# A change to a kernel

A Trainium2 kernel in raw Bass. Each change is traced through the code before it is run; then its result is given, and at the end why.

## The inputs

From the reference program:

~~~python
D_MODEL = 1024
BATCH = 1
SEQ = 256
DEPTH = 1
RET_HEADS = 4
RET_DK = 128
RET_DV = 256
RET_CHUNK = 128
ROPE_BASE = 10000.0
MOBA_HEADS = 8
MOBA_DH = 64
MOBA_BLOCK = 256
MOBA_TOPK = 3
MOBA_QBLOCK = 64
FFN_HIDDEN = ((8 * D_MODEL + 3 * 256 - 1) // (3 * 256)) * 256
RET_QK = RET_HEADS * RET_DK
RET_V = RET_HEADS * RET_DV
MOBA_W = MOBA_HEADS * MOBA_DH
IN_SPLITS = (RET_QK, RET_QK, RET_V, RET_V, MOBA_W, MOBA_W, MOBA_W, D_MODEL, D_MODEL)
IN_COLS = sum(IN_SPLITS)
RMS_EPS = 1e-6
GN_EPS = 1e-5
NEG = -1e30
DEPTH_2 = 2
N_A = DEPTH_2 // 2
N_B = DEPTH_2 - N_A
PLE_DIM = 256
FOX_HEADS = 16
FOX_HEAD_DIM = D_MODEL // FOX_HEADS
FOX_IN = 3 * D_MODEL + FOX_HEADS
FOX_GATE_BIAS = 3.0
MLA_HEADS = 16
QK_NOPE_DIM = 128
QK_ROPE_DIM = 64
V_HEAD_DIM = 128
Q_LORA_RANK = 384
KV_LORA_RANK = 256
ROPE_THETA = 10000.0
D_FF = 2816
BLOCK_Q = 128
LN_EPS = 1e-5
ALPHA = (2 * DEPTH_2) ** 0.25
BETA = (8 * DEPTH_2) ** -0.25
_drawn_inputs = setup_inputs
def setup_inputs(seed=0):
    out = dict(first_inputs(seed))
    for name, value in second_inputs(seed + 1).items():
        if name != "x":
            out[name + "_2"] = value
    return out
def setup_inputs(seed=0):
    import zlib
    import numpy as np
    out = dict(_drawn_inputs(seed))
    spreads = {}
    factors = {'norm1_w': 3.536,
     'q_norm_w': 8.0,
     'k_norm_w': 8.0,
     'norm2_w': 4.273,
     'ple_b_gate_2': 8.0,
     'fox_b_f_2': 44.36,
     'mla_q_norm_2': 8.0,
     'kv_norm_2': 8.0}
    for name, (base, spread) in spreads.items():
        noise = np.random.default_rng([zlib.crc32(name.encode()), seed]).standard_normal(out[name].shape)
        drawn = base * np.exp(spread * noise) if base else spread * noise
        out[name] = __import__('jax').numpy.asarray(drawn.astype(out[name].dtype))
    for name, factor in factors.items():
        out[name] = (out[name] * factor).astype(out[name].dtype)
    return out
~~~

## The kernel

This version passes the check below. Parts that the changes do not touch are left out, as marked.

~~~python
from contextlib import ExitStack
import math
import numpy as np
import concourse.bass as bass
from concourse import mybir
P = 128
T = 2
S = T * P
D = 1024
KD = D // P
CH = 512
RING = 3
HRING = 4
UNIT = 2048
# ... lines 15 to 17 left out
RET_H, RET_DK, RET_DV = 4, 128, 256
# ... lines 19 to 57 left out
    cols = [np.concatenate([m.transpose(1, 0, 2).reshape(S, -1).T] * (2 * P // ROPE_D), 0) for m in (cos, sin)]
# ... lines 59 to 73 left out
    def chunks(stage, m, k, c0, count, n=CH, per=4, first=0):
# ... lines 75 to 101 left out
    for k0 in (0, 4):
# ... lines 103 to 120 left out
    for k0 in (0, 4):
        dense("mla_oa0", w["mla_w_o"], k0, 4, 0, CH)
    for k0 in (0, 4):
        dense("mla_oa1", w["mla_w_o"], k0, 4, CH, CH)
    for k0 in (8, 12):
# ... lines 126 to 131 left out
def build(nc, dram, marks):
# ... lines 133 to 135 left out
    slots, before = [], []
    for u, unit in enumerate(units):
        last = [max((v for v in range(u) if slots[v] == s), default=-1) for s in range(HRING)]
        late = unit[3] is None and u - unit_at[unit[0]][0] >= 5
# ... lines 140 to 151 left out
    with ExitStack() as ctx:
        def sb(name, cols, dt=F32):
            return ctx.enter_context(nc.sbuf_tensor(name, [P, cols], dt))
        sems = {}
        def sem(name):
            sems[name] = ctx.enter_context(nc.semaphore(name))
            return sems[name]
        w_raw = [sb(f"w_raw{s}", UNIT) for s in range(RING)]
        w_hi = [sb(f"w_hi{s}", UNIT, F32R) for s in range(HRING)]
        w_lo = [sb(f"w_lo{s}", UNIT, F32R) for s in range(HRING)]
        x = sb("x", T * D)[:, :].rearrange("p (t n) -> p t n", t=T)
        xT = sb("xT", 16 * 2 * S, F32R)[:, :].rearrange("p (k a n) -> p k a n", k=16, a=2)
        xTh, xTl = xT[:, :, 0], xT[:, :, 1]
# ... lines 165 to 172 left out
        tanh = sb("tanh", T * CH)[:, :].rearrange("p (t n) -> p t n", t=T)
        gb = sb("gb", 2 * D)[:, :].rearrange("p (a n) -> p a n", a=2)
# ... lines 175 to 182 left out
        stats = sb("stats", 64)[:, :]
        row_sum = sb("row_sum", 2 * T)[:, :]
        neg_mean, sq_sum, std, rstd = (sb(n, T)[:, :] for n in ("neg_mean", "sq_sum", "std", "rstd"))
        unused = sb("unused", 1)[:, :]
        eps = sb("eps", 2)[:, :]
        squares = sb("squares", D)[:, :]
# ... lines 189 to 194 stand in the diff
        ARENA = 13824
        arena = sb("arena", ARENA)[:, :]
        class Carve:
# ... lines 198 to 207 left out
        pT = common.tiles(2, 384)
# ... lines 209 to 217 left out
        rv = c1.tiles(T, D)
        mqk = c1.tiles(4, 512)
        mqT = c1.tiles(4, S)
        mv = c1.tiles(T, 512)
        mkz = c1(2 * 4 * S).rearrange("p (a k n) -> p a k n", a=2, k=4)
        mo = mqk.rearrange("p (b t) n -> p b t n", b=2)[:, 0]
        rtmp = arena[:, 0:512]
        c1b = carve()
        ro = c1b.tiles(T, D)
# ... lines 227 to 236 stand in the diff
        kT = cm.tiles(MLA_H, S)
        vv = cm.tiles(T, MLA_H * VD)
        cq_ = cm(2 * 512)
# ... lines 240 to 249 left out
        low = ctx.enter_context(nc.psum_tensor("bank", [P, 4, CH], F32))[:, :, :]
        bank = [low[:, b] for b in range(4)]
        acc_t = ctx.enter_context(nc.psum_tensor("acc", [P, T, D], F32))
        acc = acc_t[:, :, :]
        bank += [acc[:, b // 2, (b % 2) * CH:(b % 2 + 1) * CH] for b in range(4)]
        def gate_weights(u):
# ... lines 256 to 262 stand in the diff
        x_loaded = [sem(f"x_loaded{t}") for t in range(T)]
# ... lines 264 to 270 stand in the diff
        hid_part, hid_done = sem("hid_part"), sem("hid_done")
        g_copied, u_copied = sem("g_copied"), sem("u_copied")
        g_summed, u_summed = sem("g_summed"), sem("u_summed")
        hT_hi, hT_lo = sem("hT_hi"), sem("hT_lo")
        counts = {"pe_done": 0, "act_done": 0, "dve_done": 0}
        seen = {}
        def mark(name, *label):
            counts[name] += 1
            if label:
                assert label not in found, label
                found[label] = (name, counts[name])
            return 1
# ... lines 283 to 285 left out
        def need(eng, *label):
            if not marks:
                return
            name, value = marks[label]
            if seen.get((eng, name), 0) < value:
                seen[(eng, name)] = value
                ENG[eng].wait_ge(sems[name], value)
# ... lines 293 to 308 left out
        def _(sp):
            def store_x(t, q):
                cols = slice(q * CH, (q + 1) * CH)
                sp.dma_start(dram["out"][t * P:(t + 1) * P, cols], x[:, t, cols]).then_inc(out_stored, 16)
            ENG["sp"] = sp
            def load(u):
                _, kt, n, halves = units[u]
                slot = w_raw[u % RING][:, 0:kt * n].rearrange("p (k n) -> p k n", k=kt)
# ... lines 317 to 323 stand in the diff
                def columns(m, u_slot, need_lo, i):
                    if need_lo is not None:
                        sp.wait_ge(w_lo_done[u_slot], need_lo)
                    slot = w_raw[u_slot][:, :].rearrange("p (k n) -> p k n", k=KD)
                    src = m.rearrange("(k p) n -> p k n", p=P)
                    for k in (0, KD // 2):
                        sp.dma_start(slot[:, k:k + KD // 2], src[:, k:k + KD // 2, bass.ds(i * HB, HB)])\
                            .then_inc(w_loaded[u_slot], 16)
                def down_rows(u_slot, need_lo, i):
                    sp.wait_ge(w_lo_done[u_slot], need_lo)
                    slot = w_raw[u_slot][:, :].rearrange("p (k n) -> p k n", k=2)
                    for k in range(2):
                        sp.dma_start(slot[:, k], down[bass.ds(i * HB + k * P, P), :]).then_inc(w_loaded[u_slot], 16)
# ... lines 337 to 344 left out
            for t in range(T):
                sp.dma_start(x[:, t], dram["x"][t * P:(t + 1) * P, :]).then_inc(x_loaded[t], 16)
                load(t)
            u = 2
            while u < N_UNITS:
# ... lines 350 to 355 left out
                if u == 3:
                    for name, dst in CONSTS:
                        sp.dma_start(dst, const_src[name]).then_inc(const_loaded, 16)
# ... lines 359 to 362 left out
            sp.wait_ge(out_stored, 32 * T)
        norm_src = [(dram["norm1_w"], None), (dram["norm2_w"], None)] + \
                   [(dram["ln_g"][l, j], dram["ln_b"][l, j]) for l in range(2) for j in range(4)]
        @block.gpsimd
        def _(pool):
# ... lines 368 to 374 stand in the diff
            pool.wait_ge(zeros_set, 2)
            pool.memset(mkz[0:64, 1], 0.0).then_inc(zeros_set, 1)
            for u, unit in enumerate(units):
                if u == unit_at["ffn1"][0] + 2:
                    need("pool", "ffn_out", 0, 1)
                    pool.wait_ge(w_lo_done[(u - 1) % RING], (u - 1) // RING + 1)
# ... lines 381 to 389 left out
                if u in pool_units:
                    cols, s = unit[1] * unit[2] or UNIT, slots[u]
                    pool.wait_ge(w_hi_done, u + 1)
                    pool.tensor_tensor(w_lo[s][:, 0:cols], w_raw[u % RING][:, 0:cols], w_hi[s][:, 0:cols].bitcast(F32),
                                       ALU.subtract).then_inc(w_lo_done[u % RING], 1)
        def gb_count(site):
            return 16 * (site + 1) if site < 2 else 32 * site
        def site_ready(site, t, q):
            return {"ret": ("gated", q, t), "moba": ("o", "moba", MOBA_H - 1), "mix": ("ev", f"moba_out{q}", t),
                    "fox": ("o", "fox", 8 * q + 7), "raw": ("ffn_out", 0, t)}.get(site, ("norm", site, t, q))
        TURN_BANK = {4: (4, 5, 6, 7), 8: (4, 5, 6, 7), 5: (6, 7, 1, 3)}
        def turn_bank(site, t, q, b):
            return TURN_BANK[site][2 * t + q] if site in TURN_BANK else b
# ... lines 403 to 410 left out
        def _(pe):
            ENG["pe"] = pe
            freed = {b: None for b in range(8)}
            def take(b, label):
                if freed[b]:
                    need("pe", *freed[b])
                freed[b] = label
            def transposes(b, free, label, pairs):
# ... lines 419 to 421 left out
                mm.then_inc(pe_done, mark("pe_done", *label))
# ... lines 423 to 426 left out
            class Chunk:
# ... lines 428 to 433 left out
                def run(self, *which, tiles=range(T), part=None, phase=None):
                    last = len(self.us) - 1
                    for t in tiles:
                        if which[0] == 0 and part != 1 and phase != 1:
                            take(self.banks[t], ("ev", *self.name, t))
                        for w in which:
                            u, kt = self.us[w], self.kts[w]
# ... lines 441 to 448 left out
                            k0 = sum(self.kts[:w])
                            if self.ready is None:
                                if t == 0:
                                    pe.wait_ge(w_lo_done[u % RING], u // RING + 1)
                                for j in js:
                                    a = self.slot0 + k0 + j
                                    mm = mm3(out, self.ah[:, a, tok], self.al[:, a, tok], wh[:, j, cols], wl[:, j, cols],
# ... lines 456 to 463 stand in the diff
                                def rest_of_weights(stop):
                                    pe.wait_ge(w_lo_done[u % RING], u // RING + 1)
                                    for j in js:
                                        mm = pe.matmul(out, self.ah[:, self.slot0 + k0 + j, tok], wl[:, j, cols],
# ... lines 468 to 488 left out
                            if t == 0 and w == last:
                                mm.then_inc(pe_done, mark("pe_done", "full", *self.name, 0))
# ... lines 491 to 494 left out
                            elif t == 1:
                                mm.then_inc(pe_done, mark("pe_done", "full", *self.name, 1))
# ... lines 497 to 499 left out
            def tile_steps(stage, banks, **kw):
                c = Chunk(stage, banks, **kw)
                def early():
# ... lines 503 to 505 left out
            def unit_steps(stage, banks, **kw):
                c = Chunk(stage, banks, **kw)
                return [(lambda w=w: c.run(w)) for w in range(len(c.us))]
            def to_xT(site, src, qs_=(0, 1), b0=0, between=None, tiles=range(T)):
                for t in tiles:
# ... lines 511 to 517 stand in the diff
                for t in range(T):
                    for q in qs_:
                        need("pe", "xT", site, t, q)
            def ffn(f, site, src=None, mid=None, kv_down=None, ahead=None):
# ... lines 522 to 524 left out
                def wide(u, split, b):
                    pe.wait_ge(w_lo_done[u % RING], split)
# ... lines 527 to 535 left out
                def last_up(u, split):
                    pe.wait_ge(w_lo_done[u % RING], split)
# ... lines 538 to 543 left out
                def first(b, t, ks=range(KD), parts=None):
# ... lines 545 to 547 left out
                    pe.wait_ge(w_hi_done, u + 1)
# ... lines 549 to 551 left out
                    def rest_of_weights(stop):
                        pe.wait_ge(w_lo_done[u % RING], u // RING + 1)
# ... lines 554 to 578 left out
                def down(u, split, hh, hl, first, last, tiles=range(T), between=None):
                    if tiles[0] == 0:
                        pe.wait_ge(w_lo_done[u % RING], split)
# ... lines 582 to 658 left out
            def attention(name, heads, qk, v, dv, fill):
                def scores(h):
# ... lines 661 to 668 left out
                    mm.then_inc(pe_done, mark("pe_done", "S", name, h))
# ... lines 670 to 673 left out
                def weigh(h):
# ... lines 675 to 679 left out
                    pe.matmul(b[:, dv:2 * dv], p[:, 2 * P:3 * P], v(h, 1), start=False, stop=True)\
                        .then_inc(pe_done, mark("pe_done", "PV", name, h))
# ... lines 682 to 690 left out
            def tok(t):
                return slice(t * P, (t + 1) * P)
            def turn_qk(name, src):
                for i in range(2):
                    for t in range(T):
# ... lines 696 to 710 stand in the diff
            chunk("rv0", (0, 1))
            chunk("rv1", (2, 3))
            turn_qk("rot", rqk)
            for h, stage in enumerate(("mq0", "mk0", "mv0", "rg0", "rg1")):
# ... lines 715 to 719 left out
                if h < RET_H:
# ... lines 721 to 723 left out
                    pe.matmul(b[:, S:S + P], rkT[:, h, P:S], rqT[:, h, P:S], start=True, stop=True)\
                        .then_inc(pe_done, mark("pe_done", "RS", h))
                if h >= 1:
# ... lines 727 to 734 left out
                    pe.matmul(b[:, RET_DV:], s[:, 2 * P:3 * P], v[1], start=False, stop=True)\
                        .then_inc(pe_done, mark("pe_done", "RO", g))
# ... lines 737 to 779 left out
            def last_gate(us):
                for side in range(2):
# ... lines 782 to 784 left out
                    for w, u in enumerate(us):
                        pe.wait_ge(w_lo_done[u % RING], u // RING + 1)
# ... lines 787 to 793 left out
                    if side == 0:
                        mm.then_inc(pe_done, mark("pe_done", "last_gate", 0))
                note(("last_gate", 1), "w_used", us[-1] + 1)
            for l in range(2):
                def turn_ckv():
                    for t in range(T):
                        need("pe", "ckv", t)
                        take(6 + t, ("ckvT", t))
                        for c in range(3):
                            src = cq[:, t, c * P:(c + 1) * P] if c < 2 else kr[:, t, :]
                            mm = pe.matmul(bank[6 + t][:, c * P:(c + 1) * P], src, ident, is_transpose=True,
                                           start=True, stop=True)
                        mm.then_inc(pe_done, mark("pe_done", "ckvTf", t))
# ... lines 807 to 810 left out
                def kv(c, keys=True, values=True):
                    u = unit_at["kv_up"][c]
                    pe.wait_ge(w_lo_done[u % RING], u // RING + 1)
# ... lines 814 to 817 left out
                    for i in range(2 if keys else 0):
# ... lines 819 to 823 left out
                        mm.then_inc(pe_done, mark("pe_done", "kTf", c, i))
                    if not values:
                        return
                    for t in range(T):
# ... lines 828 to 831 left out
                        if t == 0:
                            mm.then_inc(pe_done, mark("pe_done", "vf", c, 0))
                    mm.then_inc(w_used, 1)
                    note(("vf", c, 1), "w_used", u + 1)
                if l == 0:
                    v4 = Chunk("fox_v4", (2, 3), ready=2)
# ... lines 838 to 844 left out
                if l == 0:
                    v4.run(1, tiles=(0,), part=1, phase=0)
                    u = unit_at["fox_f"][0]
                    take(4, ("fz",))
                    pe.wait_ge(w_lo_done[u % RING], u // RING + 1)
                    _, wh, _, both = gate_weights(u)
                    for k in range(KD):
# ... lines 852 to 864 stand in the diff
                        if ms[0] == 0:
                            take(b, ("fT", stage))
                        pe.wait_ge(w_lo_done[u % RING], u // RING + 1)
                        wh, wl = (w[slots[u]][:, :].rearrange("p (k m n) -> p k m n", k=KD, m=2) for w in (w_hi, w_lo))
# ... lines 869 to 906 left out
                else:
# ... lines 908 to 910 left out
                    for t in range(T):
# ... lines 912 to 916 left out
                        mm.then_inc(pe_done, mark("pe_done", "cqTf", t))
# ... lines 918 to 920 left out
                    def uq(g, ms=(2, 0, 1)):
                        u = unit_at["uq"][g]
                        pe.wait_ge(w_lo_done[u % RING], u // RING + 1)
# ... lines 924 to 1000 left out
                if l == 0:
                    kv_down = Chunk("kv_down0", (4, 5), ready=5)
                    to_xT(5, x, tiles=(0,))
                    kv_down.run(0, tiles=(0,))
                    kv_down.run(1, tiles=(0,), phase=0)
        @block.scalar
# ... lines 1007 to 1017 stand in the diff
                    if units[u][0] == "fox_f":
                        raw, hi, _, both = gate_weights(u)
                        nc.scalar.activation(both, w_raw[u % RING][:, 0:KD * 64].rearrange("p (k n) -> p k n", k=KD),
                                             ACT.Copy, scale=0.0).then_inc(act_done, mark("act_done"))
                        act.wait_ge(act_done, counts["act_done"])
                    nc.scalar.activation(hi, raw, ACT.Copy).then_inc(w_hi_done, 1)
                    split[0] += 1
# ... lines 1025 to 1027 left out
            def go(label, out, in_, func=ACT.Copy, **kw):
                nc.scalar.activation(out, in_, func, **kw).then_inc(act_done, mark("act_done", *label))
            def xT_evac(site, qs_=(0, 1), slot0=0, b0=0, scale=1.0, tiles=range(T)):
                for t in tiles:
                    for q in qs_:
                        need("act", "T", site, t, q)
                        b = turn_bank(site, t, q, b0 + t * len(qs_) + q - qs_[0])
# ... lines 1035 to 1041 stand in the diff
                if b is not None:
                    act.dma_start(gb[:, 1, :], bcast_rows(b, D)).then_inc(gb_loaded, 16)
            def root_table():
                go((), unused, eps[:, 0:1], ACT.Sqrt)
            def squares_sum(site, t, rms):
                if site == 0:
                    act.wait_ge(x_loaded[t], 16)
                else:
                    need("act", *(("sum", site, t) if rms else ("mean", site, t)))
                act.wait_ge(act_done, counts["act_done"])
                go((), squares, x[:, t], ACT.Square, bias=0.0 if rms else neg_mean[:, t:t + 1],
                   accum_out=sq_sum[:, t:t + 1])
            def root(site, t, rms):
                act.wait_ge(act_done, counts["act_done"])
                e = 1 if rms else 0
                go(("std", site, t), std[:, t:t + 1], sq_sum[:, t:t + 1], ACT.Sqrt, bias=eps[:, e:e + 1], scale=1.0 / D)
# ... lines 1058 to 1060 left out
            def norm_and_turn(site, rms=False, first=None, early=None, filler=None, between=None, b0=0):
                squares_sum(site, 0, rms)
                root(site, 0, rms)
                if first is not None:
                    first()
                if early is not None:
                    split_to(early)
                if filler is not None:
                    filler()
                if site < 9:
                    xT_evac(site, b0=b0, tiles=(0,))
                squares_sum(site, 1, rms)
                root(site, 1, rms)
                if site < 9:
                    if between is not None:
                        between()
                    xT_evac(site, b0=b0, tiles=(1,))
            def load_p(l):
                act.dma_start(pin, dram["p"][l].rearrange("(t p) n -> p t n", p=P)).then_inc(p_loaded, 16)
            def ffn(f, mid=None):
# ... lines 1081 to 1087 stand in the diff
                def first_tanh(used):
                    act.wait_ge(w_used, used)
                    nc.scalar.activation(tanh[:, 0], bank[0], ACT.Tanh, scale=0.5).then_inc(tanh_done, 1)
                def crosses(b, used, dst, copied):
# ... lines 1092 to 1094 left out
                def gate_tanh(i):
                    act.wait_ge(g_summed, i + sums0)
                    nc.scalar.activation(tanh[:, 0], g_sum, ACT.Tanh, scale=0.5).then_inc(tanh_done, 1)
                def hT_round(i, used, dst):
# ... lines 1099 to 1101 left out
                    nc.scalar.activation(dst, hid, ACT.Copy).then_inc(hT_hi, 1)
# ... lines 1103 to 1122 left out
                nc.scalar.activation(hTh, bank[5].rearrange("p (k n) -> p k n", k=2), ACT.Copy).then_inc(hT_hi, 1)
# ... lines 1124 to 1147 left out
                    if 1 <= s <= heads:
                        turned(s - 1)
            def keep_keys(label, kz, j, cols, src):
# ... lines 1151 to 1173 stand in the diff
                    go(("qkT", "rot", i, t), (rqT, rkT)[i][:, :, t * P:(t + 1) * P],
                       bank[4 + 2 * i + t].rearrange("p (k n) -> p k n", k=4))
            for n, stage in enumerate(("mq0", "mk0")):
# ... lines 1177 to 1183 stand in the diff
                    go(("msq", n, t), tanh[:, 0], mqk[:, 2 * n + t], ACT.Square)
            def keep_ro(h):
                need("act", "rstats", h)
                go(("ro", h), ro[:, :, h * RET_DV:(h + 1) * RET_DV],
# ... lines 1188 to 1200 stand in the diff
            keep_ro(3)
            ahead("rg1")
            for i in range(2):
                for t in range(T):
                    need("act", "qkTf", "mnorm", i, t)
                    src = bank[4 + 2 * i + t].rearrange("p (k n) -> p k n", k=4)
                    if i:
                        keep_keys(("qkT", "mnorm", i, t), mkz, slice(0, 4), slice(t * P, (t + 1) * P), src)
                    else:
                        go(("qkT", "mnorm", i, t), mqT[:, :, t * P:(t + 1) * P], src)
            gate("rg1", (0, 1), lambda t: squares[:, t * CH:(t + 1) * CH])
            def keep_gate(n, c):
                stage, dst = f"{n}{c}", {"ga": sga, "gb": sgb}[n]
# ... lines 1214 to 1220 stand in the diff
                       2: [lambda: keep_gate("ga", 1)], 3: [lambda: split_to(unit_at["gb0"][0] + RING)],
                       4: [lambda: keep_gate("gb", 0), lambda: xT_evac("ret", (0,), slot0=8)],
                       6: [lambda: xT_evac("ret", (1,), slot0=8, b0=2)],
                       7: [lambda: split_to(unit_at["gb1"][0] + RING)], 8: [lambda: keep_gate("gb", 1)]})
# ... lines 1225 to 1236 left out
            for l in range(2):
# ... lines 1238 to 1271 left out
                if l == 0:
# ... lines 1273 to 1284 left out
                    def keep_turned(stage, b):
# ... lines 1286 to 1288 left out
                        src = bank[b].rearrange("p (k n) -> p k n", k=2)
# ... lines 1290 to 1420 left out
        def _(dve):
            ENG["dve"] = dve
            split = [0]
            def split_to(n):
                while split[0] < min(n, N_UNITS):
                    u = split[0]
                    if u not in pool_units:
                        dve.wait_ge(w_hi_done, u + 1)
                        if units[u][0] == "fox_f":
                            raw, hi, low_part, _ = gate_weights(u)
                            nc.vector.tensor_tensor(low_part, raw, hi.bitcast(F32), ALU.subtract)\
                                .then_inc(w_lo_done[u % RING], 1)
                        else:
                            lo(u, units[u][1] * units[u][2] or UNIT)
                    split[0] += 1
# ... lines 1436 to 1442 left out
            def did(ins, *label):
                ins.then_inc(dve_done, mark("dve_done", *label))
            def settle():
                dve.wait_ge(dve_done, counts["dve_done"])
# ... lines 1447 to 1461 left out
            def xT_evac(site, qs_=(0, 1), slot0=0, b0=0, scale=None, tiles=range(T)):
                for t in tiles:
                    for q in qs_:
                        need("dve", "xTh", site, t, q)
                        b = turn_bank(site, t, q, b0 + t * len(qs_) + q - qs_[0])
                        sl = (slice(None), slice(slot0 + 4 * q, slot0 + 4 * q + 4), slice(t * P, (t + 1) * P))
                        src = bank[b].rearrange("p (k n) -> p k n", k=4)
# ... lines 1469 to 1480 left out
            def norm_and_turn(site, finish, rms=False, b0=0, late=None, centred=None, scaled=None, late_too=None):
                tmp = pp if site in (5, 9) else None
                def mean(t):
# ... lines 1484 to 1496 left out
                    if t == 0:
                        dve.wait_ge(gb_loaded, gb_count(site))
# ... lines 1499 to 1503 left out
                    for q in range(2):
                        did(nc.vector.scalar_tensor_tensor(out=part(t, q), in0=x[:, t, q * CH:(q + 1) * CH],
                                                           scalar=neg_mean[:, t:t + 1], in1=gb[:, 0, q * CH:(q + 1) * CH],
                                                           op0=ALU.add, op1=ALU.mult))
                def part(t, q):
                    return tanh[:, q] if tmp is None else tmp[:, t, q * CH:(q + 1) * CH]
# ... lines 1510 to 1526 stand in the diff
                                                           in1=gb[:, 1, cols], op0=ALU.mult, op1=ALU.add),
                            "norm", site, t, q)
                def rest(t, q):
# ... lines 1530 to 1555 left out
            def ffn(f, alpha, mid=None):
# ... lines 1557 to 1561 left out
                def add_crosses(done, b, dst, copied, summed):
                    dve.wait_ge(copied, done)
                    nc.vector.tensor_tensor(halves(dst), low[:, b:b + 2, 0:S], halves(dst), ALU.add).then_inc(summed, 1)
                def hidden(i, gate):
                    dve.wait_ge(tanh_done, i + (g0 + 1))
                    nc.vector.scalar_tensor_tensor(out=hid, in0=halves(tanh[:, 0]), scalar=1.0, in1=halves(gate),
                                                   op0=ALU.add, op1=ALU.mult).then_inc(hid_part, 1)
                def hidden_up(i, up):
                    dve.wait_ge(hid_part, i + (g0 + 1))
                    nc.vector.scalar_tensor_tensor(out=hid, in0=hid, scalar=half, in1=halves(up),
                                                   op0=ALU.mult, op1=ALU.mult).then_inc(hid_done, 1)
                def halves(a):
                    return a.rearrange("p (k n) -> p k n", k=2)
                def hT_rest(i, hh, hl):
                    dve.wait_ge(hT_hi, i + (g0 + 1))
                    nc.vector.tensor_tensor(hl, hid, hh.bitcast(F32), ALU.subtract).then_inc(hT_lo, 1)
                def step(i, last=False):
                    dve.wait_ge(hT_lo, i + g0)
                    dve.wait_ge(w_hi_done, i * 3 + (u0 + 2))
                    lo(u0 + 7)
                    add_crosses(i + sums0, 0, g_sum, g_copied, g_summed)
                    dve.wait_ge(w_hi_done, i * 3 + (u0 + 3))
# ... lines 1584 to 1595 left out
                    dve.wait_ge(w_hi_done, i * 3 + (u0 + 4))
# ... lines 1597 to 1608 left out
                nc.vector.tensor_tensor(hTl, halves(bank[5]), hTh.bitcast(F32), ALU.subtract).then_inc(hT_lo, 1)
# ... lines 1610 to 1620 left out
            def attention(name, heads, out, dv, fill):
# ... lines 1622 to 1644 left out
                for s in range(heads + 3):
                    if s < heads:
                        soft(s)
                    for work in fill.get(s - 1, ()):
                        work()
# ... lines 1650 to 1660 stand in the diff
                ahead(stage)
                for t in range(T):
                    need("dve", "full", stage, t)
                    if n or t:
                        settle()
                    b = bank[2 * n + t].rearrange("p (h a n) -> p h a n", h=RET_H, a=2)
                    r = rope_ret[:, t].rearrange("p (a n) -> p a n", a=4)
# ... lines 1668 to 1677 stand in the diff
            ahead("rv0")
            ahead("rv1")
            def decay_scores(h):
# ... lines 1681 to 1729 left out
            def gated(n, t):
                return (tanh[:, t], squares[:, t * CH:(t + 1) * CH])[n]
# ... lines 1732 to 1744 left out
            for n in range(2):
                if n:
                    ahead("rg1")
                    for t in range(T):
                        times_gate(1, t)
# ... lines 1750 to 1756 stand in the diff
                    zip((0, 1, 2, 3, 4, 7, 8), [*unit_at["ga0"], *unit_at["ga1"], *unit_at["gb0"], *unit_at["gb1"]][1:])}
            fill[5] = [lambda: xT_evac("ret", (0,), slot0=8)]
            fill[6] = [lambda: xT_evac("ret", (1,), slot0=8, b0=2)]
# ... lines 1760 to 1804 left out
            for l in range(2):
# ... lines 1806 to 1979 left out
                norm_and_turn(site + 1, finish_ple, centred=lambda: ple_gate(0, 1),
                              scaled=None if l else lambda: ple_add(0, 1),
                              late=lambda: split_to(u0 + 7), late_too=lambda: split_to(u0 + 8))
    return found
def kernel(**inputs):
    import concourse.bacc as bacc
    from concourse.bass_utils import run_bass_kernel_spmd
    a = {n: np.asarray(v) for n, v in inputs.items()}
    arrays = {"x": a["x"].reshape(S, D)}
# ... lines 1989 to 1994 stand in the diff
    arrays["ple_b"] = a["ple_b_gate_2"]
    for n in ("fox_w_in", "fox_b_f", "fox_w_o", "mla_w_dq", "mla_w_o"):
        arrays[n] = a[n + "_2"][0]
    arrays["q_norm"] = a["mla_q_norm_2"][0]
# ... lines 1999 to 2004 left out
    arrays = {f"in_{n}": np.ascontiguousarray(v) for n, v in arrays.items()}
    def program(marks):
        nc = bacc.Bacc("TRN2", target_bir_lowering=False, num_devices=1, dynamic_dma_scratch_size=1024)
        dram = {n[3:]: nc.dram_tensor(n, v.shape, mybir.dt.from_np(v.dtype), kind="ExternalInput").ap()
                for n, v in arrays.items()}
        dram["out"] = nc.dram_tensor("out_x", (S, D), F32, kind="ExternalOutput").ap()
# ... lines 2011 to 2016 left out
~~~

## The check

Each version is built for the chip and then run in the instruction-level simulator with its race detector on. The run must end, and the outputs must be finite and agree with the reference within bounds. A version can fail by a data race, a semaphore race, a deadlock, NaN or inf, wrong values, a read of memory that it has not written, or a refusal by the build. The simulator fills memory that was never written with NaN and refuses most reads of bytes that still belong to an earlier tile.

## Change 1, to the kernel above

~~~diff
--- before.py
+++ after.py
@@ -189,6 +189,7 @@
         g_sum, u_sum = squares[:, 0:CH], tanh[:, 1]
         mv_ = sb("mean_var", 2 * 16)[:, :].rearrange("p (a n) -> p a n", n=2)
         rs_v, rs_y, rs_a, rs_b = (sb(f"rsqrt_{n}", 32)[:, :] for n in "vyab")
+        gain_col, half_rstd = stats[:, 48:56], neg_mean
         negmax = sb("negmax", 8)[:, :]
         psum_e = sb("exp_sum", 8)[:, :]
         rsum = sb("exp_rsum", 4)[:, :]
@@ -227,10 +228,11 @@
         sga = c1b.tiles(T, D)
         sgb = c1b.tiles(T, D)
         normed = c1b.tiles(T, D)
+        def gained(t, q):
+            return normed[:, t, q * CH:(q + 1) * CH].rearrange("p (k n) -> p k n", k=4)
         cf = carve()
         fv = cf.tiles(T, D)
         fg = decay.rearrange("p h n -> p (h n)")[0:FOX_H, 0:4 * S].rearrange("p (a n) -> p a n", a=4)
-        ones, gain_row = pT[0:1, 1, 0:P], gb[0:1, 1, :]
         fo = cf.tiles(T, D)
         fkz, fqz = (cf(2 * 8 * S).rearrange("p (a k n) -> p a k n", a=2, k=8) for _ in "kq")
         cm = carve()
@@ -256,7 +258,7 @@
             both = w_hi[slots[u]][:, 0:KD * 64].rearrange("p (k n) -> p k n", k=KD)
             return (w_raw[u % RING][:, 0:KD * FOX_H].rearrange("p (k n) -> p k n", k=KD), both[:, :, 0:FOX_H],
                     both[:, :, 32:32 + FOX_H], both)
-        w_loaded = [sem(f"w_loaded{s}") for s in range(RING)]
+        w_loaded, half_loaded = [sem(f"w_loaded{s}") for s in range(RING)], sem("half_loaded")
         w_hi_done, w_used = sem("w_hi_done"), sem("w_used")
         w_lo_done = [sem(f"w_lo_done{s}") for s in range(RING)]
         pe_done, act_done, dve_done = sem("pe_done"), sem("act_done"), sem("dve_done")
@@ -264,7 +266,7 @@
         ident_loaded, const_loaded = sem("ident_loaded"), sem("const_loaded")
         gb_loaded, out_stored = sem("gb_loaded"), sem("out_stored")
         p_loaded, aux_loaded, eps_set = sem("p_loaded"), sem("aux_loaded"), sem("eps_set")
-        ones_set = sem("ones_set")
+        half_hi, half_lo = sem("half_hi"), sem("half_lo")
         zeros_set, rope_q_loaded = sem("zeros_set"), sem("rope_q_loaded")
         gates_placed = sem("gates_placed")
         tanh_done = sem("tanh_done")
@@ -317,7 +319,8 @@
                 if u >= RING:
                     sp.wait_ge(w_lo_done[u % RING], u // RING)
                 for (k0, k1), (n0, n1), src in halves:
-                    sp.dma_start(slot[:, k0:k1, n0:n1], src).then_inc(w_loaded[u % RING], 16)
+                    sp.dma_start(slot[:, k0:k1, n0:n1], src)\
+                        .then_inc(half_loaded if u == 0 and k0 == 0 else w_loaded[u % RING], 16)
             def load_ffn(f):
                 u0 = unit_at[f"ffn{f}"][0]
                 gate, up, down = ffn_w[f]
@@ -368,7 +371,6 @@
             ENG["pool"] = pool
             pool.memset(eps[:, 0:1], LN_EPS).then_inc(eps_set, 1)
             pool.memset(eps[:, 1:2], RMS_EPS).then_inc(eps_set, 1)
-            pool.memset(ones, 1.0).then_inc(ones_set, 1)
             pool.memset(mask[:, 0:P], 0.0).then_inc(zeros_set, 1)
             pool.wait_ge(zeros_set, 1)
             pool.memset(mkz[64:P, 0], 0.0).then_inc(zeros_set, 1)
@@ -456,8 +458,11 @@
                                              w == 0 and j == 0, w == last and j == kt - 1)
                             else:
                                 stop = w == last and js[-1] == kt - 1
-                                pe.wait_ge(w_hi_done, u + 1)
+                                if u or phase == 1:
+                                    pe.wait_ge(w_hi_done, u + 1)
                                 for j in js if phase != 1 else ():
+                                    if u == 0 and t == 0:
+                                        pe.wait_ge(*((half_hi, 1) if j < kt // 2 else (w_hi_done, 1)))
                                     need("pe", "xTh", self.ready, t, (k0 + j) // 4)
                                     pe.matmul(out, self.ah[:, self.slot0 + k0 + j, tok], wh[:, j, cols],
                                               start=w == 0 and j == 0, stop=False)
@@ -511,7 +516,10 @@
                     if t and between:
                         between()
                     for q in qs_:
-                        need("pe", *site_ready(site, t, q))
+                        if site == 0:
+                            pe.wait_ge(x_loaded[t], 16)
+                        else:
+                            need("pe", *site_ready(site, t, q))
                         transposes(turn_bank(site, t, q, b0 + t * len(qs_) + q - qs_[0]), ("xT", site, t, q), ("T", site, t, q),
                                    [(j * P, src[:, t, (4 * q + j) * P:(4 * q + j + 1) * P]) for j in range(4)])
             def need_xT(site, qs_=(0, 1)):
@@ -696,15 +704,12 @@
                         need("pe", name, i, t)
                         transposes(4 + 2 * i + t, ("qkT", name, i, t), ("qkTf", name, i, t),
                                    [(j * P, src[:, 2 * i + t, j * P:(j + 1) * P]) for j in range(4)])
-            pe.wait_ge(ones_set, 1)
-            pe.wait_ge(gb_loaded, gb_count(0))
-            for q in range(2):
-                take(2 + q, ("norm", 0, 1, 1))
-                mm = pe.matmul(bank[2 + q], ones, gain_row[:, q * CH:(q + 1) * CH], start=True, stop=True)
-            mm.then_inc(pe_done, mark("pe_done", "gain0"))
             pe.wait_ge(ident_loaded, 16)
             rq = Chunk("rq0", (0, 1), ready=0)
-            to_xT(0, normed, b0=4, between=lambda: rq.run(0, tiles=(0,)))
+            to_xT(0, x, b0=4, tiles=(0,))
+            rq.run(0, tiles=(0,), phase=0)
+            to_xT(0, x, b0=4, tiles=(1,))
+            rq.run(0, tiles=(0,), phase=1)
             rq.run(1, tiles=(0,))
             rq.run(0, 1, tiles=(1,))
             chunk("rk0", (2, 3))
@@ -852,13 +857,13 @@
                         need("pe", "xTh", 2, 1, k // 4)
                         pe.matmul(bank[4][0:32 + FOX_H, 0:S], both[:, k, 0:32 + FOX_H], xTh[:, k], start=k == 0,
                                   stop=k == KD - 1)
+                    v4.run(1, tiles=(0,), phase=1)
                     for k in range(KD):
                         need("pe", "xT", 2, 1, k // 4)
                         mm = pe.matmul(bank[4][0:FOX_H, 0:S], wh[:, k], xTl[:, k], start=False, stop=k == KD - 1,
                                        skip_group_check=True)
                     mm.then_inc(w_used, 1)
                     note(("fox_f",), "w_used", u + 1)
-                    v4.run(1, tiles=(0,), phase=1)
                     v4.run(0, 1, tiles=(1,))
                     def turned(stage, b, ms=(0, 1)):
                         u = unit_at[stage][0]
@@ -1007,11 +1012,13 @@
         def _(act):
             ENG["act"] = act
             split = [0]
+            def elsewhere(u):
+                return 16 if u % RING == 0 else 0
             def split_to(n):
                 while split[0] < min(n, N_UNITS):
                     u = split[0]
                     cols = units[u][1] * units[u][2] or UNIT
-                    act.wait_ge(w_loaded[u % RING], 32 * (u // RING + 1))
+                    act.wait_ge(w_loaded[u % RING], 32 * (u // RING + 1) - elsewhere(u))
                     if before[u] >= 0:
                         act.wait_ge(w_used, before[u] + 1)
                     raw, hi = w_raw[u % RING][:, 0:cols], w_hi[slots[u]][:, 0:cols]
@@ -1035,7 +1042,7 @@
                         go(("xTh", site, t, q), xTh[:, slot0 + 4 * q:slot0 + 4 * q + 4, t * P:(t + 1) * P],
                            bank[b].rearrange("p (k n) -> p k n", k=4), scale=scale)
             def load_norm(site):
-                if site:
+                if site > 1:
                     need("act", "norm", site - 1, 1, 1)
                 g, b = norm_src[site]
                 act.dma_start(gb[:, 0, :], bcast_rows(g, D)).then_inc(gb_loaded, 16)
@@ -1081,7 +1088,7 @@
                 u0 = unit_at[f"ffn{f}"][0]
                 g0 = f * FI
                 def split_unit(u, loaded, used):
-                    act.wait_ge(w_loaded[u % RING], loaded)
+                    act.wait_ge(w_loaded[u % RING], loaded - elsewhere(u))
                     act.wait_ge(w_used, used)
                     nc.scalar.activation(w_hi[slots[u]][:, :], w_raw[u % RING][:, :], ACT.Copy).then_inc(w_hi_done, 1)
                 sums0 = f * (FI - 1)
@@ -1151,23 +1158,43 @@
                 for a in range(2):
                     rows = slice(64 * a, 64 * a + 64)
                     go(label if a else (), kz[rows, a, j, cols], src[rows])
-            def copy_chunk(stage, banks, dst):
+            def copy_chunk(stage, banks, dst, kw=lambda t: {}):
                 for t in range(T):
                     need("act", "full", stage, t)
-                    go(("ev", stage, t), dst(t), bank[banks[t]])
-            act.dma_start(gain_row, dram["norm1_w"].rearrange("(a n) -> a n", a=1)).then_inc(gb_loaded, 16)
+                    go(("ev", stage, t), dst(t), bank[banks[t]], **kw(t))
+            def keep_gained(t, q):
+                need("act", "gained", t, q)
+                go(("xTh", 0, t, q), xTh[:, 4 * q:4 * q + 4, t * P:(t + 1) * P], gained(t, q))
             act.dma_start(ident, dram["ident"]).then_inc(ident_loaded, 16)
+            act.dma_start(gain_col, dram["norm1_w"]).then_inc(gb_loaded, 16)
             act.wait_ge(eps_set, 2)
             root_table()
-            norm_and_turn(0, rms=True, early=1, between=lambda: split_to(2), b0=4)
+            act.wait_ge(half_loaded, 16)
+            nc.scalar.activation(w_hi[slots[0]][:, 0:UNIT // 2], w_raw[0][:, 0:UNIT // 2], ACT.Copy).then_inc(half_hi, 1)
+            keep_gained(0, 0)
+            act.wait_ge(w_loaded[0], 16)
+            nc.scalar.activation(w_hi[slots[0]][:, UNIT // 2:], w_raw[0][:, UNIT // 2:], ACT.Copy).then_inc(w_hi_done, 1)
+            split[0] = 1
+            keep_gained(0, 1)
+            squares_sum(0, 0, True)
+            root(0, 0, True)
+            split_to(2)
+            keep_gained(1, 0)
+            keep_gained(1, 1)
+            squares_sum(0, 1, True)
+            root(0, 1, True)
             split_to(3)
             act.wait_ge(const_loaded, N_CONST)
             load_norm(1)
             ahead("rq0")
             ahead("rk0")
+            def whole_root(t):
+                return {"scale": rstd[:, t:t + 1]}
+            for t in range(T):
+                need("act", "rstd", t)
             for n, stage in enumerate(("rv0", "rv1")):
                 ahead(stage)
-                copy_chunk(stage, (2 * n, 2 * n + 1), lambda t: rv[:, t, n * CH:(n + 1) * CH])
+                copy_chunk(stage, (2 * n, 2 * n + 1), lambda t: rv[:, t, n * CH:(n + 1) * CH], whole_root)
             for i in range(2):
                 for t in range(T):
                     need("act", "qkTf", "rot", i, t)
@@ -1177,7 +1204,7 @@
                 ahead(stage)
                 for t in range(T):
                     need("act", "full", stage, t)
-                    go(("ev", stage, t), mqk[:, 2 * n + t], bank[2 * n + t])
+                    go(("ev", stage, t), mqk[:, 2 * n + t], bank[2 * n + t], **whole_root(t))
                     act.wait_ge(act_done, counts["act_done"])
                     if n * T + t:
                         need("act", "mss", n * T + t - 1)
@@ -1188,13 +1215,13 @@
                    bank[6 + h % 2].rearrange("p (t n) -> p t n", t=T))
             keep_ro(0)
             ahead("mv0")
-            copy_chunk("mv0", (0, 1), lambda t: mv[:, t])
+            copy_chunk("mv0", (0, 1), lambda t: mv[:, t], whole_root)
             keep_ro(1)
             def gate(stage, banks, out):
                 ahead(stage)
                 for t in range(T):
                     need("act", "full", stage, t)
-                    go(("tanh", stage, t), out(t), bank[banks[t]], ACT.Tanh, scale=0.5)
+                    go(("tanh", stage, t), out(t), bank[banks[t]], ACT.Tanh, scale=half_rstd[:, t:t + 1])
             ahead("rg0", 0)
             keep_ro(2)
             gate("rg0", (2, 3), lambda t: tanh[:, t])
@@ -1214,7 +1241,8 @@
                 ahead(stage)
                 for t in range(T):
                     need("act", "full", stage, t)
-                    go(("ev", stage, t), dst[:, t, c * CH:(c + 1) * CH], bank[(2 - 2 * c) + t], ACT.Tanh, scale=0.5)
+                    go(("ev", stage, t), dst[:, t, c * CH:(c + 1) * CH], bank[(2 - 2 * c) + t], ACT.Tanh,
+                       scale=half_rstd[:, t:t + 1])
             split_to(unit_at["ga0"][0] + RING)
             attention("moba", MOBA_H,
                       {0: [lambda: keep_gate("ga", 0)], 1: [lambda: split_to(unit_at["ga1"][0] + RING)],
@@ -1510,17 +1538,14 @@
                 def inverse(t):
                     need("dve", "std", site, t)
                     did(nc.vector.reciprocal(rstd[:, t:t + 1], std[:, t:t + 1]))
-                    if site == 0:
-                        need("dve", "gain0")
-                    elif rms and t == 0:
+                    if rms and t == 0:
                         dve.wait_ge(gb_loaded, gb_count(site))
                     settle()
                 def apply(t, q):
                     cols = slice(q * CH, (q + 1) * CH)
                     if rms:
-                        gain = gb[:, 0, cols] if site else bank[2 + q]
                         did(nc.vector.scalar_tensor_tensor(out=normed[:, t, cols], in0=x[:, t, cols],
-                                                           scalar=rstd[:, t:t + 1], in1=gain,
+                                                           scalar=rstd[:, t:t + 1], in1=gb[:, 0, cols],
                                                            op0=ALU.mult, op1=ALU.mult), "norm", site, t, q)
                     else:
                         did(nc.vector.scalar_tensor_tensor(out=x[:, t, cols], in0=part(t, q), scalar=rstd[:, t:t + 1],
@@ -1650,11 +1675,40 @@
                     if 2 <= s < heads + 2:
                         gather(s - 2)
             SCALE = {"moba": MOBA_DH ** -0.5, "fox": FOX_DH ** -0.5, "mla": (NOPE + ROPE_D) ** -0.5}
-            def x_tile(t):
-                if t:
-                    split_to(1)
-                dve.wait_ge(x_loaded[t], 16)
-            norm_and_turn(0, x_tile, rms=True, b0=4, late=lambda: split_to(2))
+            def gain(t, q):
+                need("dve", "T", 0, t, q)
+                did(nc.vector.tensor_tensor(gained(t, q), bank[turn_bank(0, t, q, 4 + 2 * t + q)].rearrange("p (k n) -> p k n", k=4),
+                                            gain_col[:, 4 * q:4 * q + 4].unsqueeze(2).broadcast_to([P, 4, P]), ALU.mult),
+                    "gained", t, q)
+            def rest_gained(t, q):
+                need("dve", "xTh", 0, t, q)
+                sl = (slice(None), slice(4 * q, 4 * q + 4), slice(t * P, (t + 1) * P))
+                did(nc.vector.tensor_tensor(xTl[sl], gained(t, q), xTh[sl].bitcast(F32), ALU.subtract), "xT", 0, t, q)
+            def half_unit(n, ready, done):
+                dve.wait_ge(ready, 1)
+                cols = slice(n * UNIT // 2, (n + 1) * UNIT // 2)
+                nc.vector.tensor_tensor(w_lo[slots[0]][:, cols], w_raw[0][:, cols], w_hi[slots[0]][:, cols].bitcast(F32),
+                                        ALU.subtract).then_inc(done, 1)
+            dve.wait_ge(gb_loaded, gb_count(0))
+            gain(0, 0)
+            gain(0, 1)
+            half_unit(0, half_hi, half_lo)
+            rest_gained(0, 0)
+            dve.wait_ge(half_lo, 1)
+            half_unit(1, w_hi_done, w_lo_done[0])
+            split[0] = 1
+            rest_gained(0, 1)
+            gain(1, 0)
+            gain(1, 1)
+            split_to(2)
+            rest_gained(1, 0)
+            rest_gained(1, 1)
+            for t in range(T):
+                need("dve", "std", 0, t)
+                did(nc.vector.reciprocal(rstd[:, t:t + 1], std[:, t:t + 1]))
+                settle()
+                did(nc.vector.tensor_scalar(half_rstd[:, t:t + 1], rstd[:, t:t + 1], 0.5, None, ALU.mult), "rstd", t)
+            settle()
             split_to(3)
             dve.wait_ge(const_loaded, N_CONST)
             for n, stage in enumerate(("rq0", "rk0")):
@@ -1668,10 +1722,12 @@
                     o = rqk[:, 2 * n + t].rearrange("p (h a n) -> p h a n", h=RET_H, a=2)
                     z = rtmp.rearrange("p (h a n) -> p h a n", h=RET_H, a=2)
                     for a in range(2):
-                        did(nc.vector.tensor_tensor(z[:, :, a], b[:, :, 1 - a],
-                                                    r[:, 2 + a].unsqueeze(1).broadcast_to([P, RET_H, 64]), ALU.mult))
-                        did(nc.vector.tensor_tensor(o[:, :, a], b[:, :, a],
-                                                    r[:, a].unsqueeze(1).broadcast_to([P, RET_H, 64]), ALU.mult),
+                        did(nc.vector.scalar_tensor_tensor(out=z[:, :, a], in0=b[:, :, 1 - a], scalar=rstd[:, t:t + 1],
+                                                           in1=r[:, 2 + a].unsqueeze(1).broadcast_to([P, RET_H, 64]),
+                                                           op0=ALU.mult, op1=ALU.mult))
+                        did(nc.vector.scalar_tensor_tensor(out=o[:, :, a], in0=b[:, :, a], scalar=rstd[:, t:t + 1],
+                                                           in1=r[:, a].unsqueeze(1).broadcast_to([P, RET_H, 64]),
+                                                           op0=ALU.mult, op1=ALU.mult),
                             *(("ev", stage, t) if a else ()))
                     settle()
                     did(nc.vector.tensor_tensor(rqk[:, 2 * n + t], rqk[:, 2 * n + t], rtmp, ALU.add), "rot", n, t)
@@ -1750,7 +1806,7 @@
                     settle()
                 for t in range(T):
                     c = slice(n * CH, (n + 1) * CH)
-                    did(nc.vector.scalar_tensor_tensor(out=ro[:, t, c], in0=gated(n, t), scalar=0.5, in1=ro[:, t, c],
+                    did(nc.vector.scalar_tensor_tensor(out=ro[:, t, c], in0=gated(n, t), scalar=half_rstd[:, t:t + 1], in1=ro[:, t, c],
                                                        op0=ALU.mult, op1=ALU.mult), "gated", n, t)
             split_to(unit_at["ga0"][0] + RING)
             fill = {s: [lambda u=u: split_to(u + RING)] for s, u in
@@ -1989,6 +2045,7 @@
     for n in ("norm1_w", "w_in", "q_norm_w", "k_norm_w", "w_ret_out", "w_moba_out", "w_o", "norm2_w", "w_ffn_gate",
               "w_ffn_up", "w_ffn_down"):
         arrays[n] = a[n][0]
+    arrays["norm1_w"] = arrays["norm1_w"].reshape(D // P, P).T
     arrays["p"] = a["p_2"].reshape(2, S, PLE)
     for n in ("ffn1_w_in", "ffn1_w_out", "ffn2_w_in", "ffn2_w_out", "ln_g", "ln_b", "ple_w_gate", "ple_w_proj"):
         arrays[n] = a[n + "_2"]
~~~

### Trace

1. Diff order. Names: `gain_col`=`stats[:,48:56]`, `half_rstd`=`neg_mean`. `gained` views `normed`; `ones`/`gain_row` go. New semaphores are `half_loaded`, `half_hi`, `half_lo`; `ones_set` goes. SP sends unit 0's k0==0 half to `half_loaded`. Pool loses the `ones` memset. `Chunk.run` waits per half for unit 0. `to_xT` site 0 waits `x_loaded`. PE's gain matmuls on banks 2/3 go, and raw `x` is transposed into banks 4..7. `fox_v4` phase 1 moves. ACT subtracts `elsewhere`, and `load_norm` tests `site > 1`. ACT copies and tanh take per-partition scales. DVE gets `gain`, `rest_gained`, `half_unit` and the root loop. Rope and `gated` take scalars. The host transposes `norm1_w`.

2. Algebra. Row t of the normed input is rstd[t]*x[t]*gain, so rstd may be applied after the projection. Consumers are rq/rk (rope `scalar=rstd`), rv0/rv1, mq0/mk0 and mv0 (`whole_root`), rg0/rg1 and ga/gb. Rope multiplies both z and o, so their sum carries rstd once. mq0/mk0 are scaled before `ACT.Square` reads `mqk`. The sigmoid gates need tanh(rstd*g/2), which is `half_rstd`. For rg the 0.5 in `gated` becomes `half_rstd`, giving 0.5*rstd*g*(1+tanh). All nine splits of `IN_SPLITS` are covered. `times_gate` itself is left out.

3. Gain layout. `reshape(8,128).T` gives [128,8], column c holding feature 128c+p. The transpose puts feature (4q+j)*128+p at partition p, column j*128+token. `gain_col[:,4q:4q+4]` broadcast over the last dim matches [P,4,P]. For t=1,q=1 PE writes 4+2+1=7 and `gain` reads bank 7. One tensor input is in PSUM and the other in SBUF, which VectorE allows.

4. `gb_loaded`: the column DMA brings 16 and `gb_count(0)`=16; `load_norm(1)` brings 32 and `gb_count(1)`=32. Could the second increment satisfy DVE's first wait? ACT reaches `load_norm(1)` after `keep_gained(0,0)`, which needs "gained", marked by DVE after its wait. Ordered. Skipping the norm wait for site 1 leaves no reader of `gb` to protect, since site 0 no longer reads it. Site 2 still needs ("norm",1,1,1).

5. Unit 0 loading. If the two halves split by k at 2, k 0:2 is 1024 columns, matching `UNIT // 2`; the tuple construction is left out, though the (k0,k1) form and kt=4 fit. `w_loaded[0]` then gets 16 for unit 0; unit 3 needs 64-16=48, unit 6 needs 96-16=80. FFN waits pass through the same subtraction, and slots 1 and 2 subtract 0. Waits on `w_loaded` other than these and ACT's direct `act.wait_ge(w_loaded[0], 16)` are in no printed line.

6. Unit 0 split. ACT writes half 0 (`half_hi`), then half 1 (`w_hi_done`=1). DVE waits each, and `dve.wait_ge(half_lo, 1)` precedes the instruction that raises `w_lo_done[0]`. So `w_lo_done[0]`=1 covers both low halves, and SP's `load(3)` cannot overwrite raw data still being read. `split[0] = 1` on both engines prevents a repeat. Whether unit 0 is in `pool_units` is not printed; the old `split_to(1)` in `x_tile` shows DVE at that place.

7. PE unit 0: t=0, j=0,1 wait `half_hi`; j=2,3 wait `w_hi_done`. Is t=1 unguarded, with `if u or phase == 1` false? It runs after tile 0 on the same queue, which passed all four waits. Phase 1 waits `w_hi_done` and `w_lo_done`. Phase 0 takes bank 0, phase 1 skips `take`, and the tile-1 transposes between them use banks 6 and 7, so the open group in bank 0 is not cleared.

8. Deadlock walk. PE: T(0,0),T(0,1), then hi products need `xTh` 0,0,0. DVE: gain 0,0 and 0,1, then waits `half_hi`. ACT: half 0, keep 0,0, half 1, keep 0,1. DVE finishes both low halves and rest 0,1, then `gain(1,0)` needs T(0,1,0), which PE issues after phase 0; phase 0 needs only ACT work already issued and DVE's rest 0,0, which comes before `gain(1,0)`. ACT does `split_to(2)` before keep 1,0, so DVE's `split_to(2)` after the gains is fed. PE's unit-1 run then has its weights. No cycle.

9. `gained` data. DVE writes, ACT reads after "gained". DVE reads back only after "xTh", which follows that ACT read and hence the DVE write. xTl gets gained minus hi. PE refills banks 4..7 only on ("xT",0,t,q), later than `gain`'s bank read. Does `rv` or rope output overwrite `normed` too early? "full" for mq0, which ACT waits for before it writes `mqk`, comes after all xT of both tiles.

10. Roots. `squares_sum(0,t,True)` waits `x_loaded[t]`; `root` waits `act_done`. DVE's reciprocal needs "std", `settle()` precedes the half multiply, and "rstd" marks that multiply. ACT needs "rstd" for both t before any scaled copy. DVE's final `settle()` precedes rope, so the stale per-partition scalar that the Trainium skill's VectorE page warns of in "The DRAIN you can't avoid" is closed off. DVE's later x reads no longer have its own `x_loaded` wait, but the T labels carry PE's waits.

11. Alias lifetimes. `half_rstd` is last read by gb1 and `gated`. Does site 1 write `neg_mean`? It is RMS: `bias=0.0 if rms else neg_mean`; printed `neg_mean` use is on the mean path, first for site 2. Site 1 rewrites `rstd` after the mix, past mv0. `gain_col` is read before any retention statistics; `stats` users are left out, but DVE waits the DMA first.

12. Operands. ScalarE takes scale as a [128,1] pointer per the Trainium skill's activation page, so Copy and Tanh forms are legal. The rope form has a PSUM tensor, an SBUF tensor and an SBUF scalar, all starting at partition 0. Space does not grow.

13. Removed waits: `ones_set` guarded only the gain matmuls, and ("norm",0,1,1) was used by removed `take` calls and the narrowed `load_norm`. `site_ready` for site 0 is bypassed. Banks 2/3 start with freed None, so rk0 is first.

14. `fox_v4` phase 1 before the last fox loop: banks 2/3 against bank 4, so separate zero regions. It needs its own low weights and tile-0 xT, not tile 1. `w_used` increments printed there keep their order, because tile 0 raises only `pe_done`.

15. Weighing: no fault is found in printed lines. The riskiest access is `half_rstd` in `neg_mean` across retention and moba, closed by site 1 being RMS; next is the unit 0 half handoff, closed by the `half_lo` wait. Residual risk sits in omitted lines: `stats` columns, `pool_units`, the half shapes. The forecast is a pass.

Verdict before the run: it passes the check (chance of passing: 84 in 100).

### Result

The version passed the check. It also gave the right result on a Trainium2 chip.

## Why change 1 passed

A near version failed with a semaphore race:

~~~text
SemaphoreRace: Activation (I-6549) waits for semaphore $100 w_loaded0 >= 16, which can be met by SP (I-53) (incremented it to 16) and also by SP (I-54) (incremented it to 32): on hardware the wait may pass after either.
~~~

From that version to this one:

~~~diff
--- before.py
+++ after.py
@@ -259,5 +259,5 @@
             return (w_raw[u % RING][:, 0:KD * FOX_H].rearrange("p (k n) -> p k n", k=KD), both[:, :, 0:FOX_H],
                     both[:, :, 32:32 + FOX_H], both)
-        w_loaded = [sem(f"w_loaded{s}") for s in range(RING)]
+        w_loaded, half_loaded = [sem(f"w_loaded{s}") for s in range(RING)], sem("half_loaded")
         w_hi_done, w_used = sem("w_hi_done"), sem("w_used")
         w_lo_done = [sem(f"w_lo_done{s}") for s in range(RING)]
@@ -320,5 +320,6 @@
                     sp.wait_ge(w_lo_done[u % RING], u // RING)
                 for (k0, k1), (n0, n1), src in halves:
-                    sp.dma_start(slot[:, k0:k1, n0:n1], src).then_inc(w_loaded[u % RING], 16)
+                    sp.dma_start(slot[:, k0:k1, n0:n1], src)\
+                        .then_inc(half_loaded if u == 0 and k0 == 0 else w_loaded[u % RING], 16)
             def load_ffn(f):
                 u0 = unit_at[f"ffn{f}"][0]
@@ -1012,9 +1013,11 @@
             ENG["act"] = act
             split = [0]
+            def elsewhere(u):
+                return 16 if u % RING == 0 else 0
             def split_to(n):
                 while split[0] < min(n, N_UNITS):
                     u = split[0]
                     cols = units[u][1] * units[u][2] or UNIT
-                    act.wait_ge(w_loaded[u % RING], 32 * (u // RING + 1))
+                    act.wait_ge(w_loaded[u % RING], 32 * (u // RING + 1) - elsewhere(u))
                     if before[u] >= 0:
                         act.wait_ge(w_used, before[u] + 1)
@@ -1086,5 +1089,5 @@
                 g0 = f * FI
                 def split_unit(u, loaded, used):
-                    act.wait_ge(w_loaded[u % RING], loaded)
+                    act.wait_ge(w_loaded[u % RING], loaded - elsewhere(u))
                     act.wait_ge(w_used, used)
                     nc.scalar.activation(w_hi[slots[u]][:, :], w_raw[u % RING][:, :], ACT.Copy).then_inc(w_hi_done, 1)
@@ -1167,8 +1170,8 @@
             act.wait_ge(eps_set, 2)
             root_table()
-            act.wait_ge(w_loaded[0], 16)
+            act.wait_ge(half_loaded, 16)
             nc.scalar.activation(w_hi[slots[0]][:, 0:UNIT // 2], w_raw[0][:, 0:UNIT // 2], ACT.Copy).then_inc(half_hi, 1)
             keep_gained(0, 0)
-            act.wait_ge(w_loaded[0], 32)
+            act.wait_ge(w_loaded[0], 16)
             nc.scalar.activation(w_hi[slots[0]][:, UNIT // 2:], w_raw[0][:, UNIT // 2:], ACT.Copy).then_inc(w_hi_done, 1)
             split[0] = 1
~~~

The change splits unit 0 so that ACT starts on its first half before the second has arrived. The risk is that ACT's first wait passes on the wrong bytes.

In the near version both half DMAs raised `w_loaded[0]`, and ACT waited for 16 before reading `w_raw[0][:, 0:UNIT // 2]`. The message names that pair: `w_loaded0 >= 16`, met by SP I-53 or I-54. These are likely the k0==0 half and the other half.

The deciding rule is on the DMA skill page and agrees with the message. Completion is not FIFO per issuing engine, and two in-flight DMAs on one semaphore can fill each other's count. A partial count therefore proves neither half. On a chip the near version could read bytes of unit 0 that had not yet landed; not run.

Here `half_loaded if u == 0 and k0 == 0 else w_loaded[u % RING]` gives each half its own semaphore. `act.wait_ge(half_loaded, 16)` and `act.wait_ge(w_loaded[0], 16)` each have one source. Unit 3 cannot add early: SP waits `w_lo_done[0]` ≥ 1, which DVE raises after `w_hi_done`, itself raised after ACT's wait. `elsewhere(u)` removes the missing 16: unit 3 waits 64-16=48, which is 16+32.

The trace in hindsight. The forecast was right. Step 5 came nearest, with the counts 48 and 80, which recount correctly. It never asked why the two halves need separate semaphores, so the central risk was closed by arithmetic alone. Step 15 named the `half_lo` wait for the handoff, but the near version's fault lay earlier, at ACT's load wait.

Step 4 says that `load_norm(1)` brings 32. Read as an amount this is false: `norm_src[1]` has no second tensor, so it adds 16 and brings the total to 32, which is what `gb_count(1)` asks for. Step 13's list leaves out PE's removed `gb_loaded` wait, harmless because the gain matmuls went too.

Steps 5, 6 and 11 leaned on left-out lines: the half shapes, `pool_units` and the users of `stats`. Step 6 also inferred DVE's part from the old `split_to(1)`. The pass and the chip's right result speak against a fault in any of them.

To carry over. When a load made of several DMAs on one semaphore is to be consumed in parts, check that each partial wait has a semaphore raised only by the DMA it needs, apart from increments the waiter has already waited for and increments ordered after the wait or after the increments it counts, and that every later threshold on the old semaphore drops by the amount moved away.
